# A change to a kernel

A Trainium2 kernel in raw Bass. Each change is traced through the code before it is run; then its result is given, and at the end why.

## The inputs

From the reference program:

~~~python
D_MODEL = 1024
BATCH = 1
SEQ = 256
DEPTH = 1
HEAD_DIM = 64
BRANCH_WIDTH = D_MODEL // 2
N_BRANCHES = 4
N_HEADS = BRANCH_WIDTH // HEAD_DIM
SSM_HEADS = N_HEADS
SSM_GROUPS = 2
SSM_STATE = 128
SSM_CONV = 4
SSM_CHUNK = 256
SSM_BC = SSM_GROUPS * SSM_STATE
SSM_CONV_DIM = BRANCH_WIDTH + 2 * SSM_BC
MOBA_BLOCK = 256
MOBA_TOPK = 3
MOBA_Q_CHUNK = 64
FOX_Q_BLOCK = 128
SWA_WINDOW = 128
SWA_KV_HEADS = 2
REL_BUCKETS = 32
REL_MAX_EXACT = REL_BUCKETS // 2
REL_MAX_DISTANCE = 1024
N_BIAS_HEADS = 2 * N_HEADS
D_FF = 256 * math.ceil(8 * D_MODEL / 3 / 256)
NORM_EPS = 1e-6
SPLIT_SIZES = (
    BRANCH_WIDTH,
    SSM_CONV_DIM,
    SSM_HEADS,
    3 * BRANCH_WIDTH,
    3 * BRANCH_WIDTH,
    N_HEADS,
    BRANCH_WIDTH,
    2 * SWA_KV_HEADS * HEAD_DIM,
    N_BRANCHES * D_MODEL,
)
D_IN_PROJ = sum(SPLIT_SIZES)
SPLIT_POINTS = [int(v) for v in np.cumsum(SPLIT_SIZES)[:-1]]
DEPTH_2 = 2
N_MIXERS = 2
HG_HEADS = 8
HG_DK = D_MODEL // HG_HEADS
HG_CHUNK = 64
def setup_inputs(seed=0):
    out = dict(first_inputs(seed))
    for name, value in second_inputs(seed + 1).items():
        if name != "x":
            out[name + "_2"] = value
    return out
def setup_inputs(seed=0):
    import zlib
    import numpy as np
    out = dict(_drawn_inputs(seed))
    spreads = {}
    factors = {'conv_b': 3.041,
     'sinks': 2.7,
     'norm_mix_2': 2.747,
     'norm_ffn_2': 3.103,
     'norm_final_2': 8.113,
     'hgrn_lb_2': 7.265,
     'hgrn_norm_2': 4.163,
     'lru_conv_b_2': 8.106,
     'lru_ba_2': 64.0,
     'lru_bx_2': 60.647}
    for name, (base, spread) in spreads.items():
        noise = np.random.default_rng([zlib.crc32(name.encode()), seed]).standard_normal(out[name].shape)
        drawn = base * np.exp(spread * noise) if base else spread * noise
        out[name] = jnp.asarray(drawn.astype(out[name].dtype))
    for name, factor in factors.items():
        out[name] = (out[name] * factor).astype(out[name].dtype)
    return out
~~~

## The kernel

This version passes the check below. Parts that the changes do not touch are left out, as marked.

~~~python
import math
from contextlib import ExitStack
import numpy as np
import concourse.bass as bass
from concourse import mybir
f32 = mybir.dt.float32
f32r = mybir.dt.float32r
i32 = mybir.dt.int32
ACT = mybir.ActivationFunctionType
ALU = mybir.AluOpType
D = 1024
FF = 2816
EPS = 1e-6
# ... lines 14 to 40 left out
        self.engine = engine
        self.passed = {}
    def wait_ge(self, sem, value):
        if self.passed.get(sem.name, 0) < value:
            self.passed[sem.name] = value
            self.engine.wait_ge(sem, value)
class Own:
    def __init__(self, sem):
        self.sem = sem
        self.n = 0
    def mark(self, instruction):
        self.n += 1
        instruction.then_inc(self.sem, 1)
        return (self.sem, self.n)
def build(nc, a):
    V, A, G, T, S = nc.vector, nc.scalar, nc.gpsimd, nc.tensor, nc.sync
    vq, aq, gq, tq, sq = Waits(V), Waits(A), Waits(G), Waits(T), Waits(S)
    with ExitStack() as root:
        def sem(name):
            return root.enter_context(nc.semaphore(name))
# ... lines 61 to 66 left out
        hn = sbuf(root, "hn", [128, 2, D])
# ... lines 68 to 72 left out
        hh = sbuf(root, "hh", [128, 8, 256], f32r)
        hl = sbuf(root, "hl", [128, 8, 256], f32r)
        wrow = sbuf(root, "wrow", [128, 2, D])
        ident = sbuf(root, "ident", [128, 128])
        vec = sbuf(root, "vec", [128, 128])
        st = sbuf(root, "st", [128, 24])
# ... lines 79 to 81 left out
        banks = [root.enter_context(nc.psum_tensor(f"bank{i}", [128, 512], f32)) for i in range(8)]
# ... lines 83 to 177 left out
        def cols(key, w, n0, n, kc=8, k0=0):
# ... lines 179 to 246 left out
        for j, (pieces, _, _) in enumerate(units):
# ... lines 248 to 258 left out
        s_raw = [[sem(f"raw_landed{q}{h}") for h in range(2)] for q in range(NS)]
        s_hi = [[sem(f"whi_set{q}{h}") for h in range(2)] for q in range(NS)]
        s_lo = [[sem(f"wlo_set{q}{h}") for h in range(2)] for q in range(NS)]
        s_full = [sem(f"bank_full{b}") for b in range(8)]
        s_evac = [sem(f"bank_evacuated{b}") for b in range(8)]
        s_x = [sem("x_landed0"), sem("x_landed1")]
        s_row = [sem("row_even_landed"), sem("row_odd_landed"), sem("row_first_landed")]
        s_rowb, s_cols = sem("first_row_spread"), sem("columns_landed")
        s_small, s_u, s_w, s_hgw, s_out = (sem(n) for n in ("small_landed", "u_stored", "windows_landed", "hgrn_consts_landed", "out_stored"))
        s_const = sem("constants_set")
        s_hn, s_var, s_pow, s_diag = sem("hn_set"), sem("variance_set"), sem("rsqrt_set"), sem("factor_spread")
        s_hh, s_hlm = sem("hh_set"), sem("hl_mixed_set")
        s_conv0, s_conv, s_xbs = sem("conv_first_tap"), sem("conv_set"), sem("xbs_set")
        s_arg, s_exp, s_vec = sem("exp_argument_set"), sem("exp_set"), sem("vec_done")
        s_a = sem("decay_rate_set")
        s_xdt, s_dec, s_m = sem("xdt_set"), sem("mamba_decay_set"), sem("mamba_scores_set")
        s_sums, s_masked, s_copies = sem("sums_stored"), sem("sums_masked"), sem("u_copied")
        s_spread = [sem("decay_sums_spread"), sem("fox_sums_spread")]
        s_ymz, s_ysq, s_yn, s_bt = sem("ym_gated"), sem("ym_squared"), sem("ym_normed"), sem("bh_set")
        s_nm, s_pe, s_pn = sem("score_max_set"), sem("probabilities_set"), sem("probabilities_normed")
        s_acc, s_dk = sem("acc_added"), sem("keys_doubled")
        s_silu, s_gh, s_gl = sem("silu_set"), sem("gh_set"), sem("gl_set")
# ... lines 281 to 286 stand in the diff
        s_pad, s_uch, s_gw = sem("pad_set"), sem("ch_set"), sem("gate_weights_landed")
        s_ax, s_aa, s_ti, s_tr, s_root, s_scan = (sem(n) for n in ("input_gate_set", "decay_set", "gated_input_set", "factor_set", "root_set", "scanned"))
        s_gel, s_gy, s_hs = sem("gelu_set"), sem("gated_set"), sem("lru_out_set")
        own_v, own_a, own_p = Own(s_dve), Own(s_act), Own(s_pool)
        turns = {}
        evacuations, fills_of = [0] * 8, [0] * 8
        def turn(key, b, fills=1):
            fills_of[b] += fills
            turns[key] = (b, evacuations[b], fills_of[b])
            evacuations[b] += 1
            return b
        def free(key):
            b, n, _ = turns[key]
            return s_evac[b], n
        def full(*key):
            b, _, n = turns[key]
            return s_full[b], n
        def evac(*key):
            b, n, _ = turns[key]
            return s_evac[b], n + 1
        def bank_of(*key):
            return banks[turns[key][0]]
        used = {}
        def row_ready(i):
            return (s_row[2], 16) if i == 0 else (s_row[i % 2], 16 * ((i + 1) // 2 if i % 2 else i // 2))
        rows = [a["norm_mix"][0], a["ssm_norm_w"][0], a["norm_ffn"][0], a["norm_final"], a["norm_mix_2"][0], a["norm_ffn_2"][0],
                a["norm_mix_2"][1], a["norm_ffn_2"][1], a["norm_final_2"]]
        def row_in(i):
# ... lines 315 to 321 stand in the diff
            return evac("tr", e, 2 + k // 4) if e == 0 else evac("tr", e, k // 2)
        VAR = {k: i + 1 for i, k in enumerate(
            [("n", 0, 0), ("n", 0, 1), ("ssm", 0), ("ssm", 1), ("n", 2, 0), ("n", 2, 1), ("first", 0), ("first", 1), ("n", 3, 0), ("n", 3, 1)]
            + [("o", g2, tt) for g2 in range(2) for tt in range(2)] + [("n", e, t) for e in (5, 6, 7, 8) for t in range(2)])}
        HN = {e: 4 * i for i, e in enumerate((0, 2, 3, 5, 6, 7, 8))}
        def hn_set(e, i):
            return s_hn, HN[e] + i + 1
        CONST = {k: i + 1 for i, k in enumerate(["ident", "ones", "half", "pad", "tri"])}
        def const(name):
# ... lines 331 to 351 left out
        ROW = {0: 0, 2: 2, 3: 4, 5: 5, 6: 6, 7: 7, 8: 8}
        def factor(e, t):
            return st[:, COL[e] + t:COL[e] + t + 1]
# ... lines 355 to 372 left out
        def evacuated(*key):
            return s_evac[turns[key][0]]
        def halves_of(by_token):
            return [[(s, i) if by_token else (i, s) for i in range(2)] for s in range(2)]
        def tensor_program():
# ... lines 378 to 381 left out
            def still(out, j, m, xh, xl, ks, hi, lo, i0=0, first=True, last=True):
                wh, wl = whole(whi, j), whole(wlo, j)
# ... lines 384 to 386 left out
                for h in range(2):
                    of_half = [(i, k) for i, k in pairs if i // n == h]
                    for i, k in of_half:
                        tq.wait_ge(*hi_set(j, h))
                        tq.wait_ge(*hi(k))
# ... lines 392 to 395 left out
                    for i, k in of_half:
                        tq.wait_ge(*lo(k))
                        t = T.matmul(out, wh[:, i, c], xl[:, k, :], start=False, stop=last and (i, k) == pairs[-1])
                return t
            def moving(out, j, t, xh, xl, ks, c0, n, hi, lo, first=True, last=True):
                wh, wl = whole(whi, j), whole(wlo, j)
                r, c = slice(128 * t, 128 * t + 128), slice(c0, c0 + n)
                half_k = units[j][1] // 2
                for i, k in enumerate(ks):
                    tq.wait_ge(*hi_set(j, i // half_k))
                    tq.wait_ge(*hi(k))
                    T.matmul(out, xh[:, k, r], wh[:, i, c], start=first and i == 0, stop=False)
                for i, k in enumerate(ks):
                    tq.wait_ge(*lo_set(j, i // half_k))
                    T.matmul(out, xh[:, k, r], wl[:, i, c], start=False, stop=False)
                for i, k in enumerate(ks):
                    tq.wait_ge(*lo(k))
                    tok = T.matmul(out, xl[:, k, r], wh[:, i, c], start=False, stop=last and i == len(ks) - 1)
                return tok
            def of_norm(e):
                return (lambda k: hh_set(e, k)), (lambda k: hl_set(e, k))
            def project_columns(key, e):
                j = unit_at[key]
                b = turn(("col", *key), next_bank())
                tq.wait_ge(*free(("col", *key)))
                for m in range(units[j][2] // 128):
                    t = still(banks[b][:, 256 * m:256 * m + 256], j, m, hh, hl, range(8), *of_norm(e))
                t.then_inc(s_full[b], 1)
                used[j, 0] = used[j, 1] = full("col", *key)
            def project_tokens(key, e, between=None):
                bs = [turn(("tok", *key, 0), next_bank()), turn(("tok", *key, 1), next_bank(), 2)]
                for part in range(2):
                    j = unit_at[(*key, part)]
                    for t in range(2):
                        if part == 0:
                            tq.wait_ge(*free(("tok", *key, t)))
                        tok = moving(banks[bs[t]][:, :], j, t, hh, hl, range(4 * part, 4 * part + 4), 0, 512, *of_norm(e),
                                     first=part == 0, last=part == 1)
                        if t == 1 or part == 1:
                            tok.then_inc(s_full[bs[t]], 1)
# ... lines 436 to 439 left out
            def transposes(c, e):
                for n in range(2):
                    b = turn(("tr", e, 2 * c + n), 4 + 2 * n + c)
                    for k in range(2):
                        for t in range(2):
                            col = 512 * c + 256 * n + 128 * k
                            tq.wait_ge(*hn_set(e, 2 * c + t))
                            tq.wait_ge(*free(("tr", e, 2 * c + n)))
                            tok = T.transpose(banks[b][:, 256 * k + 128 * t:256 * k + 128 * t + 128], hn[:, t, col:col + 128], ident[:, :])
                    tok.then_inc(s_full[b], 1)
            def project_pair(keys, e):
                js = [unit_at[key] for key in keys]
                bs = [turn(("col", *key), next_bank(), 2) for key in keys]
                for part in range(2):
                    for i, j in enumerate(js):
                        for m in range(2):
                            if part == 0:
                                tq.wait_ge(*free(("col", *keys[i])))
                            tok = still(banks[bs[i]][:, 256 * m:256 * m + 256], j, m, hh, hl, range(4 * part, 4 * part + 4),
                                        *of_norm(e), i0=4 * part, first=part == m == 0, last=part == m == 1)
                        tok.then_inc(s_full[bs[i]], 1)
                        used[j, part] = (s_full[bs[i]], turns["col", *keys[i]][2] - 1 + part)
                        if part == 1 and i == 0:
                            turn(("fac", e), 4)
                            tq.wait_ge(s_diag, SPREAD[e] + 2)
                            tq.wait_ge(*free(("fac", e)))
                            for t in range(2):
                                tok = T.matmul(banks[4][:, 128 * t:128 * t + 128], diag[:, t, :], ident[:, :], start=True, stop=True)
                            tok.then_inc(s_full[4], 1)
                    if part == 0:
                        transposes(1, e)
            def add_product(key, n_units, xh, xl, hi, lo, e, by_token=False, before_last=None):
                halves = halves_of(by_token)
                def part(n, s):
                    j = unit_at[(*key, n)]
                    for t, c in halves[s]:
                        b, name = 4 + 2 * t + c, ("add", e, t, c)
# ... lines 477 to 482 stand in the diff
                            tok.then_inc(s_full[b], 1)
                    if s == 1:
                        used[j, 0] = used[j, 1] = (s_full[7], turns["add", e, 1, 1][2] - n_units + n + 1)
                for n in range(n_units - 3):
                    part(n, 0)
                    part(n, 1)
                for n in range(n_units - 3, n_units):
                    if before_last is not None and n == n_units - 2:
                        before_last()
                    part(n, 0)
                for t, c in halves[0]:
                    turn(("sq", e, t, c), 4 + 2 * t + c, 0)
                for n in range(n_units - 3, n_units):
                    if n == n_units - 1 and e != 8:
                        transposes(0, e)
                    part(n, 1)
                for t, c in halves[1]:
                    turn(("sq", e, t, c), 4 + 2 * t + c, 0)
            for t in range(2):
                for c in range(2):
                    turn(("sq", 0, t, c), 4 + 2 * t + c, 0)
            tq.wait_ge(s_row[2], 16)
            tq.wait_ge(*const("ones"))
            for c in range(2):
                T.matmul(banks[2 + c][:, :], vec[0:1, :], wrow[0:1, 0, 512 * c:512 * c + 512], start=True, stop=True).then_inc(s_rowb, 1)
            for t in range(2):
                for c in range(2):
                    b = turn(("tr", 0, 2 * t + c), 4 + 2 * t + c)
                    tq.wait_ge(*hn_set(0, 2 * t + c))
                    tq.wait_ge(*const("ident"))
                    tq.wait_ge(*free(("tr", 0, 2 * t + c)))
                    for k in range(4):
                        tok = T.transpose(banks[b][:, 128 * k:128 * k + 128], hn[:, t, 512 * c + 128 * k:512 * c + 128 * k + 128], ident[:, :])
                    tok.then_inc(s_full[b], 1)
            turn(("col", "xbc", 0), next_bank())
            wh, wl, b = whole(whi, 0), whole(wlo, 0), turns["col", "xbc", 0][0]
            tq.wait_ge(*free(("col", "xbc", 0)))
            for h in range(2):
                for m in range(2):
                    for k in range(4 * h, 4 * h + 4):
# ... lines 523 to 537 stand in the diff
            tq.wait_ge(s_cols, 128)
            tq.wait_ge(*const("ident"))
            tq.wait_ge(*free(("vec",)))
            T.transpose(banks[6][:, 0:120], vrows, ident[0:120, 0:120]).then_inc(s_full[6], 1)
            for j in range(1, 4):
                project_columns(("xbc", j), 0)
                if j == 1:
                    turn(("u",), 7)
                    tq.wait_ge(s_small, 128)
                    tq.wait_ge(*free(("u",)))
                    T.matmul(banks[7][0:16, 0:384], rb[:, 0:16], rb[:, 16:400], start=True, stop=True).then_inc(s_full[7], 1)
            j = unit_at["dtf",]
            b = turn(("dtf",), next_bank())
            tq.wait_ge(*free(("dtf",)))
            for t in range(2):
                tok = moving(banks[b][:, 144 * t:144 * t + 144], j, t, hh, hl, range(8), 0, 144, *of_norm(0))
            tok.then_inc(s_full[b], 1)
            used[j, 0] = used[j, 1] = full("dtf")
# ... lines 556 to 558 left out
            turn(("sums",), 4)
            tq.wait_ge(s_a, 2)
            tq.wait_ge(*const("tri"))
            tq.wait_ge(*free(("sums",)))
            T.matmul(banks[4][0:16, 0:256], rates[:, 0, :], tri[:, :], start=True, stop=False)
            T.matmul(banks[4][0:16, 128:256], rates[:, 1, :], tri[:, 0:128], start=False, stop=True).then_inc(s_full[4], 1)
            project_columns(("c", 3), 0)
            for tt in range(2):
                b = turn(("xst", tt), 4 + tt)
                tq.wait_ge(*free(("xst", tt)))
# ... lines 569 to 571 left out
                tok.then_inc(s_full[b], 1)
            for g in range(2):
# ... lines 574 to 576 left out
                tq.wait_ge(*free(("cb", g)))
                T.matmul(banks[b][:, 0:256], bt[:, 0:128], ct[:, 0:256], start=True, stop=True)
                T.matmul(banks[b][:, 256:384], bt[:, 128:256], ct[:, 128:256], start=True, stop=True).then_inc(s_full[b], 1)
            turn(("nac",), 4)
            tq.wait_ge(*free(("nac",)))
            T.matmul(banks[4][:, 0:8], tri[:, 0:128], aa[:, 0, :], start=True, stop=True)
            T.matmul(banks[4][:, 8:16], tri[:, 128:256], aa[:, 0, :], start=True, stop=False)
            T.matmul(banks[4][:, 8:16], tri[:, 0:128], aa[:, 1, :], start=False, stop=True).then_inc(s_full[4], 1)
            project_tokens(("cv",), 0)
            def mamba_out(h):
                c, mt = slice(64 * h, 64 * h + 64), head_rows(dec_rows, h)
                if h == 0:
                    turn(("y", 0), 6, 0)
                    turn(("y", 1), 7, 8)
                    tq.wait_ge(*free(("y", 0)))
                    tq.wait_ge(*free(("y", 1)))
# ... lines 593 to 596 left out
                T.matmul(banks[7][:, c], mt[:, 256:384], xdt[:, 1, c], start=False, stop=True).then_inc(s_full[7], 1)
# ... lines 598 to 601 left out
            def branch(i, j):
                u = unit_at["br", i, j]
                for half_ in range(2):
                    b = turn(("br", i, j, half_), next_bank())
                    tq.wait_ge(*free(("br", i, j, half_)))
# ... lines 607 to 611 left out
                    tok.then_inc(s_full[b], 1)
                used[u, 0] = used[u, 1] = full("br", i, j, 1)
            def fill(what):
# ... lines 615 to 620 left out
                elif what[0] == "ym":
                    for c in range(2):
                        b = turn(("ym", c), (3, 7)[c])
                        tq.wait_ge(s_yn, 2)
                        tq.wait_ge(*free(("ym", c)))
# ... lines 626 to 765 left out
            def lru_gates(h):
                tq.wait_ge(s_gw, 128)
                for i in range(2):
                    for n in (2 * h, 2 * h + 1):
                        b = turn(("lg", i, n), next_bank())
                        tq.wait_ge(s_conv, 8 + 2 * n + 2)
                        tq.wait_ge(*free(("lg", i, n)))
# ... lines 773 to 776 left out
                        tok.then_inc(s_full[b], 1)
# ... lines 778 to 790 left out
        def scalar_program():
            done = set()
            def split(j, h):
                if j >= NU or (j, h) in done:
                    return
                done.add((j, h))
                aq.wait_ge(s_raw[j % NS][h], raw_value[j])
                if j >= NS:
                    aq.wait_ge(*used[j - NS, h])
                A.activation(half_of(whi, j, h), half_of(raw, j, h), ACT.Copy).then_inc(s_hi[j % NS][h], 1)
            def split_to(j):
                for i in range(j + 1):
                    split(i, 0)
                    split(i, 1)
            def use(key, ahead=NS - 1):
                split_to(unit_at[key] + ahead)
            def columns(key, dst, func, scale=1.0):
                use(key)
                b = bank_of("col", *key)
                aq.wait_ge(*full("col", *key))
                A.activation(dst, two(b[:, :]), func, scale=scale).then_inc(evacuated("col", *key), 1)
            def tokens(key, dst, func, scale=(1.0, 1.0)):
                use((*key, 0))
                use((*key, 1))
                for t in range(2):
                    aq.wait_ge(*full("tok", *key, t))
                    A.activation(dst[:, t, :], bank_of("tok", *key, t)[:, :], func, scale=scale[t]).then_inc(evacuated("tok", *key, t), 1)
            def square(e, t, c):
                aq.wait_ge(*free(("sq", e, t, c)))
                A.activation(bank_of("sq", e, t, c)[:, :], x[:, t, 512 * c:512 * c + 512], ACT.Square, scale=1.0 / 32,
                             accum_out=st[:, 2 * t + c:2 * t + c + 1]).then_inc(evacuated("sq", e, t, c), 1)
            def turned(c, e):
                for n in range(2):
                    q = 2 * c + n
                    aq.wait_ge(*full("tr", e, q))
                    A.activation(hh[:, 2 * q:2 * q + 2, :], two(bank_of("tr", e, q)[:, :]), ACT.Copy).then_inc(s_hh, 1)
            def project_pair(keys, e, bc, evacs):
                j = unit_at[keys[0]]
                turned(1, e)
                split(j + 1, 1)
                split_to(j + 2)
                aq.wait_ge(*full("fac", e))
                A.activation(bc[:, :], banks[4][:, 0:256], ACT.Copy).then_inc(evacuated("fac", e), 1)
                split(j + 3, 0)
                evacs[0]()
                split(j + 3, 1)
                evacs[1]()
            def add_product(key, n_units, e, by_token=False, before_last=None, again=None):
                for n in range(n_units):
                    use((*key, n), min(2, n_units - 1 - n))
                if before_last is not None:
                    before_last()
                for s in range(2):
                    if s == 1:
                        j = unit_at[(*key, n_units - 1)]
                        split_to(j + 1)
                        split(j + 2, 0)
# ... lines 848 to 853 stand in the diff
                            y = again[:, t, :]
                            aq.wait_ge(s_y1, 2 * s + t + 1)
                            A.activation(y, y, ACT.Square, scale=1.0 / 32,
                                         accum_out=st[:, 16 + 2 * t + s:17 + 2 * t + s]).then_inc(s_y2, 1)
            for t in range(2):
# ... lines 859 to 872 stand in the diff
                             bias=vec[:, b0 + c:b0 + c + 1]).then_inc(first_set, 1)
            aq.wait_ge(*const("pad"))
            for j in range(4):
                columns(("xbc", j), xbc[:, 2 * j:2 * j + 2, 3:259], ACT.Copy)
                if j == 0:
                    aq.wait_ge(*full("vec"))
                    A.activation(vec[:, 0:120], banks[6][:, 0:120], ACT.Copy).then_inc(evacuated("vec"), 1)
                    aq.wait_ge(*evac("vec"))
                if j == 1:
                    aq.wait_ge(*full("u"))
                    A.activation(rb[0:16, 16:400], banks[7][0:16, 0:384], ACT.Copy).then_inc(evacuated("u"), 1)
# ... lines 884 to 894 left out
            for j in range(4):
                columns(("c", j), (cq if j < 2 else ck)[:, 2 * (j % 2):2 * (j % 2) + 2, :], ACT.Copy, 0.125 if j < 2 else 1.0)
                if j == 2:
                    aq.wait_ge(*full("sums"))
                    A.activation(sums[:, :], banks[4][0:16, 0:256], ACT.Copy).then_inc(evacuated("sums"), 1)
            for tt in range(2):
                aq.wait_ge(*full("xst", tt))
                A.activation(xst[:, tt, :], bank_of("xst", tt)[:, :], ACT.Copy).then_inc(evacuated("xst", tt), 1)
            for g in range(2):
                aq.wait_ge(*full("cb", g))
                A.activation(cb[:, g, :], bank_of("cb", g)[:, 0:384], ACT.Copy).then_inc(evacuated("cb", g), 1)
# ... lines 906 to 918 left out
            for tt in range(2):
                aq.wait_ge(s_ymz, tt + 1)
                A.activation(zs[:, tt, :], ym[:, tt, :], ACT.Square, accum_out=st[:, 8 + tt:9 + tt]).then_inc(s_ysq, 1)
            def branch(i, j):
                use(("br", i, j))
            def fill(what):
# ... lines 925 to 935 left out
                elif what[0] == "dk":
                    use(what)
                    b = bank_of("col", *what)
                    aq.wait_ge(*full("col", *what))
                    A.activation(dk[0:64, 0, :], b[0:64, 0:256], ACT.Copy)
                    A.activation(dk[64:128, 1, :], b[64:128, 0:256], ACT.Copy).then_inc(evacuated("col", *what), 1)
# ... lines 942 to 945 left out
                elif what[0] == "ym":
                    for c in range(2):
                        aq.wait_ge(*full("ym", c))
                        A.activation(bh[:, 0, 2 * c:2 * c + 2, :], two(bank_of("ym", c)[:, :]), ACT.Copy).then_inc(s_bt, 1)
            def turned_out(i):
                n, hp = PAIRS[i]
                for h in (2 * hp, 2 * hp + 1):
                    aq.wait_ge(*full("pt", n, h))
                    aq.wait_ge(s_u, 16)
                    if i > 0:
                        aq.wait_ge(*full("o", *PAIRS[i - 1]))
                    A.activation(ring[:, 2, h % 2, :], bank_of("pt", n, h)[:, 0:384], ACT.Copy).then_inc(evacuated("pt", n, h), 1)
# ... lines 958 to 1093 left out
            def decays(h):
                for c in range(4 * h, 4 * h + 4):
                    A.activation(aT[:, c, :], rg[:, c, :], ACT.Exp, scale=vec[:, 96 + c:97 + c]).then_inc(s_aa, 1)
# ... lines 1097 to 1104 left out
            def gated(n):
                sl = slice(2 * n, 2 * n + 2)
                aq.wait_ge(s_gy, n + 1)
                A.activation(ch[:, sl, :], yg[:, sl, :], ACT.Copy).then_inc(s_uch, 1)
# ... lines 1109 to 1138 left out
        def vector_program():
            done = set()
            own = own_v
            def split(j, h):
                if j >= NU or (j, h) in done:
                    return
                done.add((j, h))
                if on_pool(j, h):
                    return
                vq.wait_ge(*hi_set(j, h))
                V.tensor_tensor(half_of(wlo, j, h), half_of(raw, j, h), half_of(whi, j, h).bitcast(f32), ALU.subtract).then_inc(s_lo[j % NS][h], 1)
            def split_to(j):
                for i in range(j + 1):
                    split(i, 0)
                    split(i, 1)
            def use(key, ahead=NS - 1):
                split_to(unit_at[key] + ahead)
            def by_row(e, t, c, row):
                h = slice(512 * c, 512 * c + 512)
                V.tensor_tensor(hn[:, t, h], x[:, t, h], wrow[:, row % 2, h], ALU.mult).then_inc(s_hn, 1)
            def mean_of(name, e, t, c):
                col = 2 * t
                vq.wait_ge(*evac("sq", e, t, c))
                V.tensor_scalar(name, st[:, col:col + 1], st[:, col + 1:col + 2], EPS, ALU.add, ALU.add).then_inc(s_var, 1)
            def turned(c, e):
                for n in range(2):
                    q = 2 * c + n
                    sl = slice(2 * q, 2 * q + 2)
                    vq.wait_ge(*hh_set(e, 2 * q))
                    V.tensor_tensor(hl[:, sl, :], two(bank_of("tr", e, q)[:, :]), hh[:, sl, :].bitcast(f32),
                                    ALU.subtract).then_inc(evacuated("tr", e, q), 1)
            def spread_factor(e):
                for t in range(2):
                    vq.wait_ge(s_pow, VAR["n", e, t])
                    V.tensor_copy(diag[:, t, :], factor(e, t).broadcast_to([128, 128])).then_inc(s_diag, 1)
            def project_pair(keys, e, evacs):
                j = unit_at[keys[0]]
                turned(1, e)
                split(j + 1, 1)
                spread_factor(e)
                split_to(j + 2)
                split(j + 3, 0)
                evacs[0]()
                split(j + 3, 1)
                evacs[1]()
            def scaled(dst, key, e, bc):
                vq.wait_ge(*full("col", *key))
# ... lines 1186 to 1191 stand in the diff
                if before_last is not None:
                    before_last()
                for s in range(2):
                    if s == 1:
                        j = unit_at[(*key, n_units - 1)]
                        split_to(j + 1)
# ... lines 1198 to 1204 stand in the diff
                        if ef is None:
                            V.tensor_tensor(xc, xc, b[:, :], ALU.add).then_inc(evacuated("add", e, t, c), 1)
                        else:
                            V.scalar_tensor_tensor(xc, b[:, :], factor(ef, t), xc, ALU.mult, ALU.add).then_inc(evacuated("add", e, t, c), 1)
                    for t, c in halves_of(by_token)[s]:
                        vq.wait_ge(*row_ready(ROW[e]))
                        vq.wait_ge(*evac("add", e, t, c))
                        by_row(e, t, c, ROW[e])
                    if again is not None:
                        for t in range(2):
                            cs = slice(512 * s, 512 * s + 512)
                            if s == 1:
                                vq.wait_ge(s_y2, t + 1)
                            V.tensor_tensor(again[:, t, :], x[:, t, cs], wrow[:, 1, cs], ALU.mult).then_inc(s_y1, 1)
                    if e == 8:
                        f = st[:, 10 + s:11 + s]
                        mean_of(f, e, s, 1)
                        vq.wait_ge(s_pow, VAR["n", 8, s])
                        for c in range(2):
                            h = slice(512 * c, 512 * c + 512)
                            vq.wait_ge(s_hn, HN[8] + 4 * s + c + 1)
                            V.tensor_scalar(hn[:, s, h], hn[:, s, h], f, None, ALU.mult).then_inc(s_hn, 1)
                    elif s == 1 and again is None:
                        for t in range(2):
                            mean_of(factor(e, t), e, t, 1)
                    elif s == 1:
                        f1 = [st[:, 10:11], st[:, 11:12]]
                        for t in range(2):
                            mean_of(f1[t], e, t, 1)
                        for t in range(2):
                            f = factor(e, t)
                            vq.wait_ge(s_pow, VAR["first", t])
                            vq.wait_ge(s_y2, 2 + t + 1)
# ... lines 1238 to 1263 stand in the diff
                    m = own.mark(V.scalar_tensor_tensor(dst, src[:, c, k:k + 256], vec[:, w0 + 8 * k + c:w0 + 8 * k + c + 1], dst, ALU.mult, ALU.add))
                    vq.wait_ge(*m)
                V.scalar_tensor_tensor(dst, src[:, c, 3:259], vec[:, w0 + 24 + c:w0 + 25 + c], dst, ALU.mult, ALU.add).then_inc(s_conv, 1)
            for j in range(4):
                use(("xbc", j))
                for c in (2 * j, 2 * j + 1):
                    conv_taps(xbs[:, c, :], xbc, c, 0, c + 1)
            use(("dtf",))
            y0 = dtf[:, 0, :, :]
            vq.wait_ge(*full("dtf"))
# ... lines 1274 to 1276 left out
            V.tensor_tensor(y0, dtf_bank[:, :, 0:16], bias16, ALU.add).then_inc(evacuated("dtf"), 1)
            vq.wait_ge(*evac("dtf"))
            y0_set = own.mark(V.tensor_scalar(dtf[:, 0, :, 8:16], dtf[:, 0, :, 8:16], -1.0, None, ALU.mult))
            def softplus_begin(y, tmp):
                V.scalar_tensor_tensor(tmp[0], y, -1.0, y, ALU.mult, ALU.min).then_inc(s_arg, 1)
            def softplus_ratio(tmp):
                e, z, q, p = tmp
                vq.wait_ge(*own.mark(V.tensor_scalar(z, e, 2.0, None, ALU.add)))
                vq.wait_ge(*own.mark(V.reciprocal(z, z)))
                vq.wait_ge(*own.mark(V.tensor_tensor(z, z, e, ALU.mult)))
                vq.wait_ge(*own.mark(V.tensor_tensor(q, z, z, ALU.mult)))
                return own.mark(V.tensor_scalar(p, q, 1.0 / 17.0, None, ALU.mult))
# ... lines 1289 to 1295 left out
            def softplus_end(y, tmp, before):
                e, z, q, p = tmp
                vq.wait_ge(*before)
                vq.wait_ge(*own.mark(V.scalar_tensor_tensor(p, p, 1.0, z, ALU.add, ALU.mult)))
                vq.wait_ge(*own.mark(V.tensor_scalar(e, y, 0.0, None, ALU.max)))
# ... lines 1301 to 1314 left out
            vq.wait_ge(*own.mark(V.tensor_scalar(ae, ae, -1.0, None, ALU.mult)))
# ... lines 1316 to 1324 left out
            vq.wait_ge(*full("nac"))
            V.tensor_scalar(nac, banks[4][:, 0:16].rearrange("p (t n) -> p t n", n=8), -1.0, None, ALU.mult).then_inc(evacuated("nac"), 1)
# ... lines 1327 to 1339 left out
            for tt in range(2):
                vq.wait_ge(*own_ym)
                vq.wait_ge(*full("y", 1))
                V.tensor_tensor(ym[:, tt, :], ym[:, tt, :], banks[6 + tt][:, :], ALU.add).then_inc(evacuated("y", tt), 1)
# ... lines 1344 to 1346 left out
            for tt in range(2):
                sc = st[:, 8 + tt:9 + tt]
                vq.wait_ge(s_ysq, tt + 1)
                V.tensor_scalar(sc, sc, 1.0 / 512, EPS, ALU.mult, ALU.add).then_inc(s_var, 1)
            for tt in range(2):
                vq.wait_ge(s_pow, VAR["ssm", tt])
# ... lines 1353 to 1386 left out
            def logits(i):
                n, hp = PAIRS[i]
                for h in (2 * hp, 2 * hp + 1):
# ... lines 1390 to 1398 left out
                    for t, (c0, c1, w0) in enumerate(((0, 128, 0 if n == 1 else 128), (128, 384, 128 if n == 1 else 0))):
                        tok = V.tensor_tensor_reduce(out=lg[:, c0:c1], in0=b[:, c0:c1], in1=w[:, w0:w0 + c1 - c0], op0=ALU.add, op1=ALU.max,
                                                     scale=1.0, scalar=sinks[:, h:h + 1] if n == 3 else -3e38, accum_out=mx[:, t:t + 1])
# ... lines 1402 to 1555 left out
            for t in range(2):
                for h in range(2):
                    cs = slice(512 * h, 512 * h + 512)
# ... lines 1559 to 1644 left out
        def gpsimd_program():
            done = set()
            def split_to(j):
                for i in range(j + 1):
                    split(i)
            def split(j):
                if j >= NU or j in done:
                    return
                done.add(j)
                if on_pool(j, 1):
                    gq.wait_ge(*hi_set(j, 1))
                    G.tensor_tensor(half_of(wlo, j, 1), half_of(raw, j, 1), half_of(whi, j, 1).bitcast(f32), ALU.subtract).then_inc(s_lo[j % NS][1], 1)
# ... lines 1657 to 1738 left out
            def add_product(key, n_units, e, twice=False):
# ... lines 1740 to 1753 left out
                else:
                    for t in range(2):
                        power(st[:, 10 + t:11 + t], ("first", t)).then_inc(s_pow, 1)
                    for t in range(2):
                        f = factor(e, t)
                        gq.wait_ge(*own_p.mark(power(f, ("n", e, t))))
                        G.tensor_tensor(f, f, st[:, 10 + t:11 + t], ALU.mult).then_inc(s_pow, 1)
# ... lines 1761 to 1767 left out
            def products(j):
                gq.wait_ge(s_f, j + 1)
                for m in (2, 4, 8, 16, 32, 64):
                    pair = totals(j, m // 2).rearrange("p (n o) -> p n o", o=2)
                    t = G.tensor_tensor(totals(j, m).rearrange("p (n o) -> p n o", o=1), pair[:, :, 0:1], pair[:, :, 1:2], ALU.mult)
                    if m < 64:
                        gq.wait_ge(*own_p.mark(t))
# ... lines 1775 to 1782 left out
            for t in range(2):
                for c in range(2):
                    gq.wait_ge(*full("add", 3, t, c))
# ... lines 1786 to 1798 left out
            for g2 in range(2):
# ... lines 1800 to 1802 left out
                for tt in range(2):
                    power(mstat[:, 8 * tt + 4 * g2:8 * tt + 4 * g2 + 4], ("o", g2, tt), 4).then_inc(s_pow, 1)
            add_product(("ho",), 4, 5)
            feed_forward(1, 6)
            for t in range(2):
                for c in range(2):
                    gq.wait_ge(*full("add", 6, t, c))
# ... lines 1810 to 1814 left out
        def sync_program():
            S.dma_start(wrow[0:1, 0, :], rows[0].rearrange("(o n) -> o n", o=1)).then_inc(s_row[2], 16)
            S.dma_start(x[:, 0, :], a["x"][0, 0:128, :]).then_inc(s_x[0], 16)
            S.dma_start(x[:, 1, :], a["x"][0, 128:256, :]).then_inc(s_x[1], 16)
            def load(j, h):
                pieces, kc, _ = units[j]
                dst = half_of(raw, j, h)
                if j >= NS:
                    sq.wait_ge(*lo_set(j - NS, h))
                for c0, w, src in pieces:
                    S.dma_start(dst[:, :, c0:c0 + w], src[:, kc // 2 * h:kc // 2 * h + kc // 2, :]).then_inc(s_raw[j % NS][h], 16)
# ... lines 1826 to 1828 left out
            for i, name in enumerate(("dt_bias", "forget_bias", "a_log", "d_skip", "sinks")):
# ... lines 1830 to 1832 left out
            S.dma_start(rb[:, 16:400], a["c_onehot"]).then_inc(s_small, 16)
            for j in range(NS, NU):
                load(j, 0)
                load(j, 1)
                k = j - unit_at["g", 1, 2]
                if 0 <= k < 8 and k % 2 == 0:
                    h, c = k // 4, k // 2 % 2
                    for i, name in enumerate(("lru_wx_2", "lru_wa_2")):
                        src = a[name][0, 2 * h + c].rearrange("(c p) n -> p c n", p=128)
                        S.dma_start(gw[:, h, 2 * c:2 * c + 2, 256 * i:256 * i + 256], src).then_inc(s_gw, 16)
# ... lines 1843 to 1849 stand in the diff
        tensor_program()
        scalar_program()
        vector_program()
        gpsimd_program()
        sync_program()
_INS = ['x', 'w_in', 'conv_w', 'conv_b', 'dt_bias', 'a_log', 'd_skip', 'ssm_norm_w', 'forget_bias', 'sinks', 'rel_bias',
        'w_branch', 'w_out', 'norm_mix', 'norm_ffn', 'w_ffn_gate', 'w_ffn_up', 'w_ffn_down', 'norm_final',
        'norm_mix_2', 'norm_ffn_2', 'norm_final_2', 'hgrn_w_in_2', 'hgrn_lb_2', 'hgrn_norm_2', 'hgrn_w_out_2',
        'lru_w_in_2', 'lru_conv_w_2', 'lru_conv_b_2', 'lru_wa_2', 'lru_ba_2', 'lru_wx_2', 'lru_bx_2',
        'lru_lambda_2', 'lru_w_out_2', 'ffn_w_in_2', 'ffn_w_out_2']
# ... lines 1860 to 1866 left out
    given.update(c_onehot=onehot, c_hsel=hsel, c_levels=levels)
# ... lines 1868 to 1877 left out
~~~

## The check

Each version is built for the chip and then run in the instruction-level simulator with its race detector on. The run must end, and the outputs must be finite and agree with the reference within bounds. A version can fail by a data race, a semaphore race, a deadlock, NaN or inf, wrong values, a read of memory that it has not written, or a refusal by the build. The simulator fills memory that was never written with NaN and refuses most reads of bytes that still belong to an earlier tile.

## Change 1, to the kernel above

~~~diff
--- before.py
+++ after.py
@@ -281,6 +281,7 @@
         s_dve, s_act, s_pool = sem("dve_own"), sem("act_own"), sem("pool_own")
         s_y1, s_y2 = sem("first_normed"), sem("first_normed_squared")
         s_x1 = sem("x_normed")
+        s_psq, s_last = sem("last_piece_squared"), sem("last_rows_scaled")
         s_fsig, s_f, s_k, s_q0, s_q, s_tot = (sem(n) for n in ("f_sigmoid", "f_set", "k_level_set", "q_silu", "q_level_set", "totals_set"))
         s_s, s_gsil, s_g, s_z = sem("scores_selected"), sem("g_silu", ), sem("g_scaled"), sem("scores_zeroed")
         s_osq, s_og = sem("o_squared"), sem("og_set")
@@ -315,7 +316,7 @@
             n = rows[i].shape[0]
             return wrow[:, i % 2, 0:n], rows[i].rearrange("(o n) -> o n", o=1).broadcast_to([128, n])
         def hh_set(e, k):
-            return s_hh, 4 * e + (2 + k // 4 if e == 0 else k // 2) + 1
+            return s_hh, 4 * e + (1 + 2 * (k // 4) if e == 0 else k // 2) + 1
         def hl_set(e, k):
             if e == 1:
                 return s_hlm, k // 2 + 1
@@ -477,6 +478,12 @@
                         if n == 0:
                             turn(name, b, n_units if b == 7 else 1)
                             tq.wait_ge(*free(name))
+                        if e == 8 and n == n_units - 1 and t == c == 1:
+                            moving(banks[7][:, 0:256], j, t, xh, xl, [2 * n, 2 * n + 1], 512, 256, hi, lo, first=False).then_inc(s_full[7], 1)
+                            turn(("last",), 3)
+                            tq.wait_ge(*free(("last",)))
+                            moving(banks[3][:, 0:256], j, t, xh, xl, [2 * n, 2 * n + 1], 768, 256, hi, lo).then_inc(s_full[3], 1)
+                            continue
                         tok = moving(banks[b][:, :], j, t, xh, xl, [2 * n, 2 * n + 1], 512 * c, 512, hi, lo,
                                      first=n == 0, last=n == n_units - 1)
                         if b == 7 or n == n_units - 1:
@@ -523,15 +530,14 @@
                         tq.wait_ge(*hi_set(0, h))
                         tq.wait_ge(*hh_set(0, k))
                         T.matmul(banks[b][:, 256 * m:256 * m + 256], wh[:, k, 128 * m:128 * m + 128], hh[:, k, :], start=k == m == 0, stop=False)
-            for h in range(2):
+                for m in range(2):
+                    for k in range(4 * h, 4 * h + 4):
+                        tq.wait_ge(*hl_set(0, k))
+                        T.matmul(banks[b][:, 256 * m:256 * m + 256], wh[:, k, 128 * m:128 * m + 128], hl[:, k, :], start=False, stop=False)
                 for m in range(2):
                     for k in range(4 * h, 4 * h + 4):
                         tq.wait_ge(*lo_set(0, h))
-                        T.matmul(banks[b][:, 256 * m:256 * m + 256], wl[:, k, 128 * m:128 * m + 128], hh[:, k, :], start=False, stop=False)
-                for m in range(2):
-                    for k in range(4 * h, 4 * h + 4):
-                        tq.wait_ge(*hl_set(0, k))
-                        t = T.matmul(banks[b][:, 256 * m:256 * m + 256], wh[:, k, 128 * m:128 * m + 128], hl[:, k, :], start=False, stop=m == 1 and k == 7)
+                        t = T.matmul(banks[b][:, 256 * m:256 * m + 256], wl[:, k, 128 * m:128 * m + 128], hh[:, k, :], start=False, stop=m == 1 and k == 7)
             t.then_inc(s_full[b], 1)
             used[0, 0] = used[0, 1] = full("col", "xbc", 0)
             turn(("vec",), 6)
@@ -848,6 +854,16 @@
                         if e != 8:
                             turned(0, e)
                     for t, c in halves_of(by_token)[s]:
+                        if e == 8 and t == c == 1:
+                            aq.wait_ge(*free(("sq", 8, 1, 1)))
+                            A.activation(banks[7][:, 0:256], x[:, 1, 512:768], ACT.Square, scale=1.0 / 32, accum_out=st[:, 12:13]).then_inc(s_psq, 1)
+                            aq.wait_ge(*evac("last"))
+                            A.activation(banks[7][:, 256:512], x[:, 1, 768:1024], ACT.Square, scale=1.0 / 32,
+                                         accum_out=st[:, 3:4]).then_inc(evacuated("sq", 8, 1, 1), 1)
+                            aq.wait_ge(s_pow, VAR["n", 8, 1])
+                            aq.wait_ge(s_hn, HN[8] + 7)
+                            A.activation(hn[:, 1, 512:1024], hn[:, 1, 512:1024], ACT.Copy, scale=st[:, 11:12]).then_inc(s_last, 1)
+                            continue
                         square(e, t, c)
                     if again is not None:
                         for t in range(2):
@@ -859,14 +875,13 @@
                 aq.wait_ge(s_x[t], 16)
                 for c in range(2):
                     square(0, t, c)
-            split(0, 0)
-            for t in range(2):
-                for c in range(2):
-                    if t == c == 1:
-                        split(0, 1)
+            for c in range(2):
+                for t in range(2):
                     aq.wait_ge(*full("tr", 0, 2 * t + c))
                     A.activation(hh[:, 4 * c:4 * c + 4, 128 * t:128 * t + 128],
                                  bank_of("tr", 0, 2 * t + c)[:, :].rearrange("p (k t) -> p k t", k=4), ACT.Copy).then_inc(s_hh, 1)
+                    if t == c:
+                        split(0, c)
             def conv_first(dst, src, c, w0, b0, ready, first_set):
                 aq.wait_ge(*ready)
                 A.activation(dst, src[:, c, 0:256], ACT.Identity, scale=vec[:, w0 + c:w0 + c + 1],
@@ -1186,6 +1201,28 @@
                 vq.wait_ge(*evac("fac", e))
                 V.tensor_tensor(dst, two(bank_of("col", *key)[:, :]), bc[:, :].rearrange("p (o t) -> p o t", o=1).broadcast_to([128, 2, 256]),
                                 ALU.mult).then_inc(evacuated("col", *key), 1)
+            def last_rows(ef):
+                row = wrow[:, ROW[8] % 2, :]
+                vq.wait_ge(*row_ready(ROW[8]))
+                for key, b, cs, rs in ((("add", 8, 1, 0), 6, slice(0, 512), slice(0, 512)), (("add", 8, 1, 1), 7, slice(512, 1024), slice(512, 768)),
+                                       (("last",), 3, slice(768, 1024), slice(768, 1024))):
+                    xc = x[:, 1, cs]
+                    vq.wait_ge(*full(*key))
+                    V.scalar_tensor_tensor(xc, banks[b][:, 0:cs.stop - cs.start], factor(ef, 1), xc, ALU.mult, ALU.add).then_inc(evacuated(*key), 1)
+                    vq.wait_ge(*evac(*key))
+                    if b != 7:
+                        V.tensor_tensor(hn[:, 1, rs], x[:, 1, rs], row[:, rs], ALU.mult).then_inc(s_hn, 1)
+                V.tensor_tensor(hn[:, 1, 512:768], x[:, 1, 512:768], row[:, 512:768], ALU.mult).then_inc(s_hn, 1)
+                vq.wait_ge(*evac("sq", 8, 1, 0))
+                vq.wait_ge(s_psq, 1)
+                most = own.mark(V.tensor_scalar(st[:, 13:14], st[:, 2:3], st[:, 12:13], EPS, ALU.add, ALU.add))
+                f = st[:, 11:12]
+                vq.wait_ge(*most)
+                vq.wait_ge(*evac("sq", 8, 1, 1))
+                V.tensor_scalar(f, st[:, 13:14], st[:, 3:4], None, ALU.add).then_inc(s_var, 1)
+                vq.wait_ge(s_pow, VAR["n", 8, 1])
+                vq.wait_ge(s_hn, HN[8] + 5)
+                V.tensor_scalar(hn[:, 1, 0:512], hn[:, 1, 0:512], f, None, ALU.mult).then_inc(s_hn, 1)
             def add_product(key, n_units, e, ef=None, by_token=False, before_last=None, again=None):
                 for n in range(n_units):
                     use((*key, n), min(2, n_units - 1 - n))
@@ -1198,7 +1235,9 @@
                         split(j + 2, 0)
                         if e != 8:
                             turned(0, e)
-                    added = []
+                    if e == 8 and s == 1:
+                        last_rows(ef)
+                        return
                     for t, c in halves_of(by_token)[s]:
                         b, xc = bank_of("add", e, t, c), x[:, t, 512 * c:512 * c + 512]
                         vq.wait_ge(*full("add", e, t, c))
@@ -1238,26 +1277,34 @@
                             m = own.mark(V.tensor_scalar(f, st[:, 16 + 2 * t:17 + 2 * t], st[:, 17 + 2 * t:18 + 2 * t], f1[t], ALU.add, ALU.mult))
                             vq.wait_ge(*m)
                             V.tensor_scalar(f, f, f1[t], EPS, ALU.mult, ALU.add).then_inc(s_var, 1)
-            def normed(t, c):
+            by_row_set = {}
+            def times_row(t, c):
                 h = slice(512 * c, 512 * c + 512)
                 vq.wait_ge(s_x[t], 16)
                 vq.wait_ge(s_rowb, c + 1)
+                by_row_set[t, c] = own.mark(V.tensor_tensor(hn[:, t, h], x[:, t, h], banks[2 + c][:, :], ALU.mult))
+            def normed(t, c):
+                h = slice(512 * c, 512 * c + 512)
+                vq.wait_ge(*by_row_set[t, c])
                 vq.wait_ge(s_pow, VAR["n", 0, t])
-                V.scalar_tensor_tensor(hn[:, t, h], x[:, t, h], factor(0, t), banks[2 + c][:, :], ALU.mult, ALU.mult).then_inc(s_hn, 1)
+                V.tensor_scalar(hn[:, t, h], hn[:, t, h], factor(0, t), None, ALU.mult).then_inc(s_hn, 1)
+            times_row(0, 0)
+            times_row(0, 1)
             mean_of(factor(0, 0), 0, 0, 1)
+            times_row(1, 0)
             normed(0, 0)
             mean_of(factor(0, 1), 0, 1, 1)
             normed(0, 1)
+            times_row(1, 1)
             normed(1, 0)
             normed(1, 1)
-            for t in range(2):
-                if t == 1:
-                    split_to(0)
-                for c in range(2):
+            for c in range(2):
+                for t in range(2):
                     h = (slice(0, 128), slice(4 * c, 4 * c + 4), slice(128 * t, 128 * t + 128))
-                    vq.wait_ge(s_hh, 2 * t + c + 1)
+                    vq.wait_ge(s_hh, 2 * c + t + 1)
                     V.tensor_tensor(hl[h], bank_of("tr", 0, 2 * t + c)[:, :].rearrange("p (k t) -> p k t", k=4), hh[h].bitcast(f32),
                                     ALU.subtract).then_inc(evacuated("tr", 0, 2 * t + c), 1)
+                split(0, c)
             def conv_taps(dst, src, c, w0, n):
                 vq.wait_ge(s_conv0, n)
                 for k in (1, 2):
@@ -1843,7 +1890,10 @@
             for t in range(2):
                 for c in range(2):
                     h = slice(512 * c, 512 * c + 512)
-                    sq.wait_ge(s_hn, HN[8] + 4 * t + 3 + c)
+                    if t == c == 1:
+                        sq.wait_ge(s_last, 1)
+                    else:
+                        sq.wait_ge(s_hn, HN[8] + (8 if t == 1 else 3 + c))
                     S.dma_start(a["out"][0, 128 * t:128 * t + 128, h], hn[:, t, h]).then_inc(s_out, 16)
             sq.wait_ge(s_out, 64)
             sq.wait_ge(s_u, 16)
~~~

### Trace

**Step 1. Diff inventory.**
- Semaphores `s_psq` and `s_last` are added.
- `hh_set` for e=0 changes from counts 3/4 to 2/4.
- Tensor `add_product`: for e=8, last unit, t=c=1, the product is split over bank 7 columns 0:256 and bank 3 columns 0:256 (turn `("last",)`).
- First projection: its three groups are reordered within each h.
- Scalar `add_product`: two half squares into bank 7, with accumulators `st` 12 and 3, then a scale of `hn[:,1,512:1024]`.
- Scalar start: c becomes the outer loop, and split(0,c) follows t==c.
- Vector: `last_rows` replaces s=1 of e=8, and `added` goes.
- Vector start: `times_row` into `hn`, then `normed` in place; the hl loop becomes c-outer.
- Sync: output waits change.

**Step 2. hh counts.** ACT now increments `s_hh` for (c,t) = (0,0) 1, (0,1) 2, (1,0) 3, (1,1) 4. `hh_set(0,k)` gives 2 for k=0..3 and 4 for k=4..7, so both token halves of chunk c are written. DVE waits `s_hh, 2 * c + t + 1`, the same numbering. The counts agree.

**Step 3. hl.** `hl_set(0,k)` is `evac("tr", 0, 2 + k // 4)`, meaning the t=1 banks 6 and 7. DVE runs (c0,t0), (c0,t1), split, (c1,t0), (c1,t1). The t=0 half precedes the t=1 half of the same c, and the VectorE queue is strict FIFO. The (c0,t0) write is issued before an instruction that itself waits `s_hh` 2. The relation between the two halves is the one the old order had, with one instruction fewer between them. The eight-stage pipe could make issue order matter, but a DVE op starts only after its predecessor drains or overlaps its tail, and the increment comes at the later op's completion. That places the earlier op's write before it.

**Step 4. Can the opening stall?** ACT does hh(c0,t0), split(0,0), hh(c0,t1), hh(c1,t0), hh(c1,t1), split(0,1). split(0,0) needs only the raw load. DVE split(0,0) needs `hi_set(0,0)`, which ACT issues before hh(c1,*). PE transposes (t,c) wait `s_hn` 1..4, and `normed` increments in order 00, 01, 10, 11. The transposes use banks 4..7, all filled before the projection. No cycle exists.

**Step 5. First projection.** For h=0 the first matmul, k=m=0, has `start`, which clears the whole bank's bits. The m=1 columns then overwrite on first touch. Later groups use start=False, including all of h=1. Each product set (wh·hh, wh·hl, wl·hh) appears once per k and m. The waits on `hi_set`, `hh_set`, `hl_set` and `lo_set` all remain, and stop falls on m=1, k=7. The sum is complete.

**Step 6. `times_row` and banks 2/3.** The last reader of these banks was `normed(1,1)`. It is now `times_row(1,1)`, issued before `normed(1,0)`. Does later reuse of banks 2 and 3 remain ordered? `normed(1,1)` waits `by_row_set[1, 1]` and then gives `s_hn` 4. PE waits `hn_set(0, 3)` = 4 before any projection. That orders the reuse. The in-place RAW on `hn` is closed by `vq.wait_ge(*by_row_set[t, c])`.

**Step 7. Rowb before variance.** DVE now waits `s_rowb` 1 before its first `s_var` increment. PE's spread needs `s_row[2]` and `const("ones")`. If the ones were set by Pool after its first power, this would cycle. The constant writers are left out. `CONST` numbers "ones" 2, before "half" 3. The printed lines show no dependence of the ones on a variance, so no cycle can be shown.

**Step 8. Tensor, e=8 tail.** Token halves[1] is (1,0), (1,1). Units n=0..n_units-2 write all of bank 7, increment 1 each. The last unit adds columns 512:768 into bank 7[0:256] with start=False and gives increment n_units, matching `turn(name, 7, n_units)`. Columns 768:1024 of the last unit alone go to bank 3 with start=True. Question: is the earlier partial sum in bank 7[256:512] lost? `last_rows` gives key `("add", 8, 1, 1)` the slice 512:1024, so `banks[b][:, 0:512]` is added, the partial included. Bank 3 is then added to 768:1024. All terms are present once.

**Step 9. Stop and used.** Bank 7[256:512] is read without a stop flag. The Trainium skill's PSUM page says `last_mm` has no observable effect and allows a synchronised mid-group read. Here `full` orders the read, and the unchanged first projection also never stops m=0. `used` for the last unit counts only the bank 7 piece, while the bank 3 piece still reads weights. A reuse would need unit j+NS; this closing product (e=8) is followed only by output stores, so no such unit exists.

**Step 10. Banks in flight.** DVE reads bank 7 while PE writes bank 3: distinct banks. Bank 3 is guarded by `free(("last",))`, with fills raised by 1 and one increment given. ACT writes bank 7 only after `free(("sq", 8, 1, 1))`, which is DVE's evacuation of the add. PE no longer writes bank 7.

**Step 11. x regions.** ACT squares `x[:,1,512:768]` while DVE adds into 768:1024, which is disjoint. The second square waits `evac("last")`. DVE's hn for 768:1024 waits it too, and hn for 512:768 follows the wait on evac of bank 7.

**Step 12. Statistics.** st13 = st2 + st12 + EPS after `evac("sq", 8, 1, 0)` and `s_psq`. Then f = st13 + st3 after `most` and `evac("sq", 8, 1, 1)`. There is one `s_var` increment, as `mean_of` gave, so VAR stays valid. Could st12/13 be factor columns? `COL` is left out. If they hold factor(ef,·), the t=0 reads precede the s=1 adds, and factor(ef,1) is last read before `evac("last")`. DVE writes st13 after that wait, and ACT writes st12 after bank 7's evacuation. If st12 were factor(ef,1), the "last" add could read it late, but `factor` takes COL+t and the printed pairs (8,9), (10,11) start even, so t=1 would be 13.

**Step 13. s_hn.** HN[8]=24. Token 0 gives 25..28. `last_rows` gives 29 (0:512), 30 (768:1024), 31 (512:768), 32 (scaled 0:512). ACT waits 31 and `s_pow` before scaling 512:1024. DVE waits 29 and `s_pow`. Sync waits 27, 28, 32 and `s_last` 1. Each store follows its scale.

**Step 14. Legality and removals.** ACTIVATE takes a [128,1] pointer scale, and `hn` and `st` are in SBUF. DVE reads one PSUM tensor per op. `added` has no printed reader. The early return skips only what `last_rows` restates, and the row_ready wait is kept.

**Step 15. Forecast.** No fault is found. The riskiest new access is DVE's read of the partial sum in bank 7[256:512]; `vq.wait_ge(*full(*key))` closes it against PE, and the 512-wide slice keeps the sum whole. Residual risk lies in the hidden `COL` and constant order. The version should pass.

Verdict before the run: it passes the check (chance of passing: 83 in 100).

### Result

The version passed the check. It also gave the right result on a Trainium2 chip.

## Why change 1 passed

A near version failed with a data race:

~~~text
PsumBankConflict: PSUM bank conflict (core 0): DVE READ(bank7) and the earlier PE WRITE(bank7) both use PSUM bank 7, partitions 0-31, and nothing orders them: the earlier instruction is PE instruction #7789 and engine DVE is only synchronized with PE instructions through #7783.
Prior Instruction I-9100 :  PE Matmult out=[dt.float32@bank7_set+256:[[512, 128], [1, 256]]] in=[dt.float32r@whi_set+1792:[[6144, 128], [1, 256]], dt.float32r@gl_2_set+5504:[[5632, 128], [1, 128]]] start_tensor_calc=False stop_tensor_calc=True tile_size=(128, 128) tile_position=(0, 0)  update:S[bank_full7]++1
[cut]
~~~

From that version to this one (the hunks that bear on the fault; 3 others are left out):

~~~diff
--- before.py
+++ after.py
@@ -472,5 +472,4 @@
             def add_product(key, n_units, xh, xl, hi, lo, e, by_token=False, before_last=None):
                 halves = halves_of(by_token)
-                pieces = 2 if e == 8 else 1
                 def part(n, s):
                     j = unit_at[(*key, n)]
@@ -478,10 +477,11 @@
                         b, name = 4 + 2 * t + c, ("add", e, t, c)
                         if n == 0:
-                            turn(name, b, n_units + pieces - 1 if b == 7 else 1)
+                            turn(name, b, n_units if b == 7 else 1)
                             tq.wait_ge(*free(name))
-                        if b == 7 and n == n_units - 1 and pieces == 2:
-                            for i in range(2):
-                                moving(banks[7][:, 256 * i:256 * i + 256], j, t, xh, xl, [2 * n, 2 * n + 1], 512 * c + 256 * i, 256, hi, lo,
-                                       first=False, last=i == 1).then_inc(s_full[7], 1)
+                        if e == 8 and n == n_units - 1 and t == c == 1:
+                            moving(banks[7][:, 0:256], j, t, xh, xl, [2 * n, 2 * n + 1], 512, 256, hi, lo, first=False).then_inc(s_full[7], 1)
+                            turn(("last",), 3)
+                            tq.wait_ge(*free(("last",)))
+                            moving(banks[3][:, 0:256], j, t, xh, xl, [2 * n, 2 * n + 1], 768, 256, hi, lo).then_inc(s_full[3], 1)
                             continue
                         tok = moving(banks[b][:, :], j, t, xh, xl, [2 * n, 2 * n + 1], 512 * c, 512, hi, lo,
@@ -856,11 +856,11 @@
                     for t, c in halves_of(by_token)[s]:
                         if e == 8 and t == c == 1:
-                            aq.wait_ge(s_piece, 1)
+                            aq.wait_ge(*free(("sq", 8, 1, 1)))
                             A.activation(banks[7][:, 0:256], x[:, 1, 512:768], ACT.Square, scale=1.0 / 32, accum_out=st[:, 12:13]).then_inc(s_psq, 1)
-                            aq.wait_ge(*free(("sq", 8, 1, 1)))
+                            aq.wait_ge(*evac("last"))
                             A.activation(banks[7][:, 256:512], x[:, 1, 768:1024], ACT.Square, scale=1.0 / 32,
                                          accum_out=st[:, 3:4]).then_inc(evacuated("sq", 8, 1, 1), 1)
                             aq.wait_ge(s_pow, VAR["n", 8, 1])
-                            aq.wait_ge(s_hn, HN[8] + 6)
+                            aq.wait_ge(s_hn, HN[8] + 7)
                             A.activation(hn[:, 1, 512:1024], hn[:, 1, 512:1024], ACT.Copy, scale=st[:, 11:12]).then_inc(s_last, 1)
                             continue
@@ -1203,21 +1203,18 @@
                                 ALU.mult).then_inc(evacuated("col", *key), 1)
             def last_rows(ef):
-                bank, n = s_full[7], full("add", 8, 1, 1)[1]
                 row = wrow[:, ROW[8] % 2, :]
-                ends = [full("add", 8, 1, 0), (bank, n - 1), (bank, n)]
-                adds = [evacuated("add", 8, 1, 0), s_piece, evacuated("add", 8, 1, 1)]
-                for i, (b, b0, c0, w) in enumerate(((6, 0, 0, 512), (7, 0, 512, 256), (7, 256, 768, 256))):
-                    xc = x[:, 1, c0:c0 + w]
-                    vq.wait_ge(*ends[i])
-                    V.scalar_tensor_tensor(xc, banks[b][:, b0:b0 + w], factor(ef, 1), xc, ALU.mult, ALU.add).then_inc(adds[i], 1)
-                    vq.wait_ge(*(evac("add", 8, 1, 0), (s_piece, 1), evac("add", 8, 1, 1))[i])
-                    vq.wait_ge(*row_ready(ROW[8]))
-                    t = V.tensor_tensor(hn[:, 1, c0:c0 + w], xc, row[:, c0:c0 + w], ALU.mult)
-                    if i != 1:
-                        t.then_inc(s_hn, 1)
-                    if i == 1:
-                        vq.wait_ge(*evac("sq", 8, 1, 0))
-                        vq.wait_ge(s_psq, 1)
-                        most = own.mark(V.tensor_scalar(st[:, 13:14], st[:, 2:3], st[:, 12:13], EPS, ALU.add, ALU.add))
+                vq.wait_ge(*row_ready(ROW[8]))
+                for key, b, cs, rs in ((("add", 8, 1, 0), 6, slice(0, 512), slice(0, 512)), (("add", 8, 1, 1), 7, slice(512, 1024), slice(512, 768)),
+                                       (("last",), 3, slice(768, 1024), slice(768, 1024))):
+                    xc = x[:, 1, cs]
+                    vq.wait_ge(*full(*key))
+                    V.scalar_tensor_tensor(xc, banks[b][:, 0:cs.stop - cs.start], factor(ef, 1), xc, ALU.mult, ALU.add).then_inc(evacuated(*key), 1)
+                    vq.wait_ge(*evac(*key))
+                    if b != 7:
+                        V.tensor_tensor(hn[:, 1, rs], x[:, 1, rs], row[:, rs], ALU.mult).then_inc(s_hn, 1)
+                V.tensor_tensor(hn[:, 1, 512:768], x[:, 1, 512:768], row[:, 512:768], ALU.mult).then_inc(s_hn, 1)
+                vq.wait_ge(*evac("sq", 8, 1, 0))
+                vq.wait_ge(s_psq, 1)
+                most = own.mark(V.tensor_scalar(st[:, 13:14], st[:, 2:3], st[:, 12:13], EPS, ALU.add, ALU.add))
                 f = st[:, 11:12]
                 vq.wait_ge(*most)
~~~

The risky place is the last token's tail, where VectorE starts adding before TensorE has finished. The last unit's product for the final 256 columns goes to another bank: `turn(("last",), 3)` and `moving(banks[3][:, 0:256], ...)`. The preceding `moving(banks[7][:, 0:256], ...)` carries the last fill of bank 7. `vq.wait_ge(*full(*key))` for `("add", 8, 1, 1)` therefore waits for every TensorE write to that bank. Columns 256:512 there hold the sum without the last unit, and bank 3 supplies the rest.

The near version kept both pieces in bank 7. VectorE waited for `(bank, n - 1)` and read columns 0:256 while TensorE wrote from column 256. The message names that write, `bank7_set+256`. One piece is two k values times three products, six matmuls, exactly the gap from #7783 to #7789. So the wait covered the first piece and nothing covered the second. ScalarE's square after `s_piece` also wrote bank 7 without waiting for the second piece (not run past the first report). Here it waits for `free(("sq", 8, 1, 1))`.

The deciding rule is that two engines must be ordered per PSUM bank and quadrant, even on disjoint columns. It comes from the PSUM skill page, and the message agrees. A synchronised mid-group read is allowed on hardware by the same page.

The trace in hindsight. The forecast was right. Step 10 decided it: "distinct banks", with step 8 showing that no term is lost. Three steps hold false words. Step 9 calls the first projection "unchanged", though this change reorders its groups, as step 1 lists; its stop condition, m=1 and k=7, is as before. Step 3: "with one instruction fewer between them". Before, at least two VectorE instructions stood between the two token halves of a chunk, among them the split of half 0; now there are none. Step 7: "DVE now waits `s_rowb` 1 before its first `s_var` increment"; `times_row(0, 1)` also precedes it, so the value is 2. Step 7 rested on left-out constant writers, step 12 on a guess about `COL`, step 9 on an unseen unit list, and step 3 on reasoning about pipe overlap. The pass settles that no cycle over the constants and no damaging overlap in `st` arises; the correct chip result is consistent with both.

To carry over. When a matmul's tail is split so that another engine can start early, check that the piece still being written lies in a different PSUM bank from the piece being read, and that the wait covers the last TensorE write to the bank read.
